# Pairing the probability-times-V products of the causal attention loop, with second transposed-probability buffers and two column slots in the output PSUM bank

A Trainium2 kernel in raw Bass, reviewed for correctness before it was run.

## The reference

~~~python
import jax, jax.numpy as jnp
from jax import lax
import numpy as np
D_MODEL = 1024
BATCH = 1
SEQ = 1024
DEPTH = 1
N_MEM = 256
EPS = 1e-6
POOL_WINDOWS = (2, 4, 8, 16)
N_POOL_GROUPS = len(POOL_WINDOWS)
POOL_WIDTH = D_MODEL // 2
POOL_GC = POOL_WIDTH // N_POOL_GROUPS
FOX_HEADS = 8
FOX_DH = 64
FOX_WIDTH = FOX_HEADS * FOX_DH
Q_BLOCK = 128
GATE_WIDTH = 2 * D_MODEL
IN_SPLITS = (POOL_WIDTH, POOL_WIDTH + FOX_WIDTH, POOL_WIDTH + 2 * FOX_WIDTH,
             POOL_WIDTH + 3 * FOX_WIDTH, POOL_WIDTH + 3 * FOX_WIDTH + FOX_HEADS)
IN_COLS = POOL_WIDTH + 3 * FOX_WIDTH + FOX_HEADS + GATE_WIDTH
X_HEADS = 4
X_DH = 128
X_WIDTH = X_HEADS * X_DH
D_FF = ((8 * D_MODEL // 3 + 255) // 256) * 256
kernel_name = "hybrid_pool_fox_gated_block"
def rmsnorm(x, g):
    xf = x.astype(jnp.float32)
    y = xf * lax.rsqrt(jnp.mean(xf * xf, axis=-1, keepdims=True) + EPS)
    return (y * g.astype(jnp.float32)).astype(x.dtype)
def pool_mixer(u, pool_w, pool_scale):
    B, S, _ = u.shape
    uf = u.astype(jnp.float32)
    cs = jnp.cumsum(uf, axis=1)
    t = jnp.arange(S)
    outs = []
    for g, w in enumerate(POOL_WINDOWS):
        sl = slice(g * POOL_GC, (g + 1) * POOL_GC)
        cs_g = cs[..., sl]
        shifted = jnp.pad(cs_g, ((0, 0), (w, 0), (0, 0)))[:, :S]
        cnt = jnp.minimum(t + 1, w).astype(jnp.float32)[None, :, None]
        outs.append((cs_g - shifted) / cnt - uf[..., sl])
    d = jnp.stack(outs, axis=2).astype(u.dtype)
    y = jnp.einsum('bsgc,gcd->bsgd', d, pool_w).reshape(B, S, POOL_WIDTH)
    return y * pool_scale
def forgetting_attention(q, k, v, f_logit):
    B, S, H, dh = q.shape
    q = q.transpose(0, 2, 1, 3)
    k = k.transpose(0, 2, 1, 3)
    v = v.transpose(0, 2, 1, 3)
    c = jnp.cumsum(jax.nn.log_sigmoid(f_logit.astype(jnp.float32)), axis=1).transpose(0, 2, 1)
    scale = dh ** -0.5
    outs = []
    for i in range(S // Q_BLOCK):
        q0, q1 = i * Q_BLOCK, (i + 1) * Q_BLOCK
        qb = q[:, :, q0:q1]
        kp, vp, cp = k[:, :, :q1], v[:, :, :q1], c[:, :, :q1]
        s = jnp.einsum('bhqd,bhkd->bhqk', qb, kp).astype(jnp.float32) * scale
        s = s + c[:, :, q0:q1, None] - cp[:, :, None, :]
        mask = (q0 + jnp.arange(Q_BLOCK))[:, None] >= jnp.arange(q1)[None, :]
        s = jnp.where(mask[None, None], s, -1e30)
        p = jax.nn.softmax(s, axis=-1).astype(v.dtype)
        outs.append(jnp.einsum('bhqk,bhkd->bhqd', p, vp))
    o = jnp.concatenate(outs, axis=2)
    return o.transpose(0, 2, 1, 3).reshape(B, S, H * dh)
def memory_cross_attention(h, mem_n, w_xq, w_xkv, w_xo):
    B, S, _ = h.shape
    M = mem_n.shape[1]
    q = (h @ w_xq).reshape(B, S, X_HEADS, X_DH)
    kv = (mem_n @ w_xkv).reshape(B, M, 2, X_HEADS, X_DH)
    k, v = kv[:, :, 0], kv[:, :, 1]
    s = jnp.einsum('bshd,bmhd->bhsm', q, k).astype(jnp.float32) * (X_DH ** -0.5)
    p = jax.nn.softmax(s, axis=-1).astype(v.dtype)
    o = jnp.einsum('bhsm,bmhd->bshd', p, v).reshape(B, S, X_WIDTH)
    return o @ w_xo
def setup_inputs(seed: int = 0) -> dict:
    key = jax.random.key(seed)
    ks = jax.random.split(key, 24)
    f32 = jnp.float32
    def nrm(k, shape, fan_in):
        return jax.random.normal(k, shape, f32) * (fan_in ** -0.5)
    def gain(k, shape):
        return 1.0 + 0.05 * jax.random.normal(k, shape, f32)
    L = DEPTH
    return {
        "x": jax.random.normal(ks[0], (BATCH, SEQ, D_MODEL), f32),
        "mem": jax.random.normal(ks[1], (BATCH, N_MEM, D_MODEL), f32),
        "norm_mix_g": gain(ks[2], (L, D_MODEL)),
        "w_in": nrm(ks[3], (L, D_MODEL, IN_COLS), D_MODEL),
        "b_forget": 3.0 + 0.5 * jax.random.normal(ks[4], (L, FOX_HEADS), f32),
        "b_gate": 0.02 * jax.random.normal(ks[5], (L, GATE_WIDTH), f32),
        "pool_w": nrm(ks[6], (L, N_POOL_GROUPS, POOL_GC, POOL_GC), POOL_GC),
        "pool_scale": gain(ks[7], (L, POOL_WIDTH)),
        "w_pool_out": nrm(ks[8], (L, POOL_WIDTH, D_MODEL), POOL_WIDTH),
        "w_fox_out": nrm(ks[9], (L, FOX_WIDTH, D_MODEL), FOX_WIDTH),
        "w_out": nrm(ks[10], (L, D_MODEL, D_MODEL), D_MODEL),
        "norm_x_g": gain(ks[11], (L, D_MODEL)),
        "norm_mem_g": gain(ks[12], (L, D_MODEL)),
        "w_xq": nrm(ks[13], (L, D_MODEL, X_WIDTH), D_MODEL),
        "w_xkv": nrm(ks[14], (L, D_MODEL, 2 * X_WIDTH), D_MODEL),
        "w_xo": nrm(ks[15], (L, X_WIDTH, D_MODEL), X_WIDTH),
        "norm_ffn_g": gain(ks[16], (L, D_MODEL)),
        "w_ffn_in": nrm(ks[17], (L, D_MODEL, 2 * D_FF), D_MODEL),
        "w_ffn_out": nrm(ks[18], (L, D_FF, D_MODEL), D_FF),
        "norm_final_g": gain(ks[19], (D_MODEL,)),
    }
def reference(x, mem, norm_mix_g, w_in, b_forget, b_gate, pool_w, pool_scale,
              w_pool_out, w_fox_out, w_out, norm_x_g, norm_mem_g, w_xq, w_xkv, w_xo,
              norm_ffn_g, w_ffn_in, w_ffn_out, norm_final_g):
    B, S, D = x.shape
    for l in range(DEPTH):
        h = rmsnorm(x, norm_mix_g[l])
        proj = h @ w_in[l]
        u_pool, q, k, v, f_logit, g_logit = jnp.split(proj, IN_SPLITS, axis=-1)
        y_pool = pool_mixer(u_pool, pool_w[l], pool_scale[l]) @ w_pool_out[l]
        y_fox = forgetting_attention(q.reshape(B, S, FOX_HEADS, FOX_DH),
                                     k.reshape(B, S, FOX_HEADS, FOX_DH),
                                     v.reshape(B, S, FOX_HEADS, FOX_DH),
                                     f_logit + b_forget[l]) @ w_fox_out[l]
        gates = jax.nn.sigmoid(g_logit + b_gate[l])
        g_pool, g_fox = gates[..., :D], gates[..., D:]
        x = x + (g_pool * y_pool + g_fox * y_fox) @ w_out[l]
        hx = rmsnorm(x, norm_x_g[l])
        mem_n = rmsnorm(mem, norm_mem_g[l])
        x = x + memory_cross_attention(hx, mem_n, w_xq[l], w_xkv[l], w_xo[l])
        hf = rmsnorm(x, norm_ffn_g[l])
        gu = hf @ w_ffn_in[l]
        gt, up = gu[..., :D_FF], gu[..., D_FF:]
        x = x + (jax.nn.silu(gt) * up) @ w_ffn_out[l]
    return rmsnorm(x, norm_final_g)
_drawn_inputs = setup_inputs
def setup_inputs(seed=0):
    import zlib
    import numpy as np
    out = dict(_drawn_inputs(seed))
    spreads = {}
    factors = {'b_gate': 8.0, 'norm_x_g': 8.0, 'norm_mem_g': 7.502, 'norm_ffn_g': 8.0}
    for name, (base, spread) in spreads.items():
        noise = np.random.default_rng([zlib.crc32(name.encode()), seed]).standard_normal(out[name].shape)
        drawn = base * np.exp(spread * noise) if base else spread * noise
        out[name] = __import__('jax').numpy.asarray(drawn.astype(out[name].dtype))
    for name, factor in factors.items():
        out[name] = (out[name] * factor).astype(out[name].dtype)
    return out
~~~

## The kernel before

This version passed the check below.

Parts that the change does not touch are left out, as marked.

~~~python
from contextlib import ExitStack
import concourse.bass as bass
from concourse import mybir
FP32 = mybir.dt.float32
F32R = mybir.dt.float32r
BF16 = mybir.dt.bfloat16
ALU = mybir.AluOpType
ACT = mybir.ActivationFunctionType
AX = mybir.AxisListType.X
P = 128
S = 1024
D = 1024
T = S // P
KD = D // P
HALF = 512
EPS = 1e-6
WINDOWS = (2, 4, 8, 16)
NG = len(WINDOWS)
PAD = 16
POOL_W = D // 2
HEADS, DH = 8, 64
PAIRS = HEADS // 2
FOX_W = HEADS * DH
MEM = 256
XH, XDH = 4, 128
XW = XH * XDH
DFF = ((8 * D // 3 + 255) // 256) * 256
NJ = DFF // (2 * P)
MASKED = -1e30
HIGHEST = 3e38
RAWS, SLOTS = 2, 3
F_ROWS = 32
L_COLS = HEADS * S // P
POOL_SPLITS = (0,2,4,6,)
COL_Q = POOL_W
COL_K = COL_Q + FOX_W
COL_V = COL_K + FOX_W
COL_F = COL_V + FOX_W
COL_G = COL_F + HEADS
C_PO = 0
C_FO = C_PO + 4
C_WO = C_FO + 4
C_XK = C_WO + 8
C_XV = C_XK + 4
C_XQ = C_XV + 4
C_XO = C_XQ + 4
C_FF = C_XO + 4
N_CHUNKS = C_FF
XT_MEM, XT_CROSS = 0, 2
XO_ORDER = [(t, n) for half in range(2) for n in range(2) for t in range(4 * half, 4 * half + 4)]
XO_ADDED = {tn: 2 * T + i + 1 for i, tn in enumerate(XO_ORDER)}
XO_OUT = {tn: 2 * (T - 1) + i + 1 for i, tn in enumerate(XO_ORDER)}
N_X, N_MEM, N_CROSS, N_FFN, N_OUT = 0, T, T + 2, 2 * T + 2, 3 * T + 2
OPS = ("B11", "B21", "B22", "T3", "T1", "T2", "T4")
P1, P2, P3, P7, P5, P6, P4 = range(7)
PAIRS_F = 2 * NJ
ORDER = ([(0, P1), (0, P2), (1, P1), (1, P2)] + [(0, q) for q in range(2, 7)] + [(1, q) for q in range(2, 7)]
         + [(g, q) for g in range(2, PAIRS_F) for q in range(7)])
NTH = {gq: n for n, gq in enumerate(ORDER)}
N_PROD = len(ORDER)
RING = 10
LEAD = 7
S_AT = (0, 5, 3, 4, 1, 6, 2)
LAST = (4, 5, 6, 7, 0, 1, 2, 3)
PROD2 = 7
STEPS = PROD2 * NJ
GROUPS = ((0, 4), (4, 8), (8, 11))
SLOTS2 = 4
BANKS2 = ((2, 3, 4, 6), (0, 1, 5, 7))
T_AT = ("B11", "B22", "B12", "B12", "B11", "B12", "B21")
def evictions():
    at, n = {}, 0
    for g, q in ORDER:
        for what in {P2: ("C11",), P6: ("U2", "U3", "U4", "C22", "C12"), P4: ("C21",)}.get(q, ()):
            n += 1
            at[what, g] = n
    return at
EV = evictions()
EV2_OPS = (4, 4, 4, 20, 4, 8, 4)
EV2 = [sum(EV2_OPS[:i + 1]) for i in range(PROD2)]
EV2_TOKEN = [EV2[4] + 2 * (i + 1) for i in range(4)] + [EV2[5] + i + 1 for i in range(4)]
FREED = {P2: "C11", P3: "C12", P7: "U3", P5: "C22", P6: "U2", P4: "C21"}
NF = 16
PAIR_COL = ([COL_G + 2 * P * i for i in range(4)] + [COL_G + D, 0, 2 * P, COL_G + D + 2 * P, COL_G + D + 4 * P]
            + [COL_V, COL_V + 2 * P, COL_Q, COL_K, COL_Q + 2 * P, COL_K + 2 * P, COL_G + D + 6 * P])
GATE_OF = {0: 0, 1: 2, 2: 4, 3: 6, 4: 8, 7: 10, 8: 12, 15: 14}
U_PAIRS, V_PAIRS, QK0, QK_REST = (5, 6), (9, 10), (11, 12), (13, 14)
LAST_PAIR = NF - 1
STEADY = (P1, P2, P3, P6, P5, P7, P4)
EARLY = 4
STAGE = ([(g, q) for g in range(EARLY) for q in (P1, P2)]
         + [(0, P3), (0, P5), (0, P6), (0, P7), (1, P3), (1, P5), (1, P6), (0, P4), (1, P7), (1, P4)]
         + [(g, q) for g in (2, 3) for q in (P3, P6, P5, P7, P4)]
         + [(g, q) for g in range(EARLY, LAST_PAIR) for q in STEADY] + [(LAST_PAIR, q) for q in (P1, P2, P6)])
DEFER = (P7, P4, P5, P3)
ORDER1 = STAGE + [(LAST_PAIR, q) for q in DEFER]
NTH1 = {gq: n for n, gq in enumerate(ORDER1)}
N_STAGE, N_FRONT = len(STAGE), len(ORDER1)
RING1 = 6
LEAD1 = 4
QUADS = ("C11", "C12", "C21", "C22")
UNIT_SEQ = ([(q, t) for q in ("B11", "B21", "B22", "T1") for t in range(4)] + [("T3", 0), ("T3", 1)]
            + [("T2", t) for t in range(4)] + [("T3", 2), ("T3", 3)] + [("T4", t) for t in range(4)])
FIRST_UNITS = (0, 1, 4, 2, 3, 5, 6, 7)
UNITS_AFTER = {2: (8, 9), 3: (10, 11), 4: (12, 13), 5: (14, 15), 6: (16, 17), 7: (18, 19), 8: (20, 21), 9: (22, 23),
               12: (24, 25), 13: (26, 27)}
UNITS_FOR = {(0, P1): 4, (0, P2): 8, (0, P3): 12, (0, P5): 16, (0, P6): 22, (0, P7): 24, (0, P4): 28}
SPLITS_IN = {0: (3, 4), 1: (), 2: (5,), 3: (6,), 4: (7,), 5: (8,), 6: (9,), 7: (10, 11), 9: (12,), 10: (13, 14), 11: (15,), 12: (16,), 13: (17,), 19: (), 20: (23, 24)}
SPLIT_AT = {5: 0, 7: 1, 12: 2, 18: 3, 23: 4, 28: 5, 32: 6}
FIRST_FILL = (2, 2, 2, 2, 1, 0, 1, 1, 1, 0, 1, 0, 1, 0, 1, 1, 1, 1, 2, 1, 1, 1, 1, 0)
NEXT_FILL = ((0, 2, 1, 1, 2, 2, 1, 2) + (1, 2, 1, 1, 2, 2, 2, 2, 2, 2, 1, 1, 1, 1, 1, 2)
             + (1, 4, 2, 2, 2, 2, 2, 2, 2, 2, 1, 1, 1, 1, 1, 3))
DEFER_DONE = {0: 0, 1: 1, 4: 2, 7: 3}
MIXED_IN = {8: (0, 1), 9: (2, 3), 10: (4, 5, 6), 11: (7,)}
FILL = [0]
for part in range(8 * T):
    FILL.append(FILL[-1] + (FIRST_FILL + NEXT_FILL)[part])
GATED_IN = {part: v for part in range(24, 8 * T) for v in range(16) if FILL[part] <= 24 + 4 * v + 3 < FILL[part + 1]}
SPLIT_HI = {1: (0, 0, 1), 2: (0, 1, 2), 3: (1, 0, 1), 4: (1, 1, 2), 5: (2, 0, 2), 6: (3, 0, 2)}
MIX_BANK = (3, 7, 1)
# ... lines 121 to 124 left out
def front_counts():
    copied, summed, stored, signed = {}, {}, {}, {}
    nc_, ns_, ng_ = 0, 0, 0
    for n, (g, q) in enumerate(STAGE):
# ... lines 129 to 131 left out
        for what in summed_at(g, q):
            ns_ += 1
            summed[what, g] = ns_
            if g in GATE_OF and g != LAST_PAIR and what in QUADS:
                ng_ += 1
                signed[what, g] = ng_
    for i in range(4):
        n = 0
        for g in range(NF):
            if g in GATE_OF or g in QK_REST or (g in QK0 and i >= 2):
                n += 1
                stored[i, g] = n
    return copied, summed, stored, signed
FX, FEV, FST, FSIG = front_counts()
def front_bank(g, q):
    if g < EARLY:
        return {P2: 4 + g % 2, P3: 4 + 2 * (g % 2), P5: 5 + 2 * (g % 2), P4: 4 + 2 * (g % 2)}.get(q, g)
    x, y, z, w = front_banks(g)
    return {P1: x, P6: x, P7: x, P2: y, P4: y, P3: z, P5: w}[q]
def front_banks(g):
    return (2, 3, 6, 7) if g % 2 else (0, 1, 4, 5)
def front_unit(u):
    q, t = UNIT_SEQ[u]
    return q, t, u if u < 8 else 6 + u % 2 if u < 24 else (0, 5)[u % 2]
def unit_count(u):
    return FIRST_UNITS.index(u) + 1 if u < 8 else u + 1
def build(nc, x, mem, norm_mix_g, w_in, b_forget, b_gate, pool_w, pool_scale, w_pool_out,
          w_fox_out, w_out, norm_x_g, norm_mem_g, w_xq, w_xkv, w_xo, norm_ffn_g, w_ffn_in,
          w_ffn_out, norm_final_g, out):
    x2, mem2, out2 = x[0], mem[0], out[0]
    w_in, w_out, w_xq, w_xkv, w_xo = w_in[0], w_out[0], w_xq[0], w_xkv[0], w_xo[0]
    w_pool_out, w_fox_out, pool_w = w_pool_out[0], w_fox_out[0], pool_w[0]
    w_ffn_in, w_ffn_out = w_ffn_in[0], w_ffn_out[0]
    gate_dram = nc.dram_tensor("gate_dram", [2 * KD, P, S], FP32).ap()
    qk_dram = nc.dram_tensor("qk_dram", [6, P, S], FP32).ap()
    d_dram = nc.dram_tensor("d_dram", [NG, P, S], FP32).ap()
    f_dram = nc.dram_tensor("f_dram", [2, HEADS, S], FP32).ap()
    negc_dram = nc.dram_tensor("negc_dram", [HEADS, S], FP32).ap()
    xr_dram = nc.dram_tensor("xr_dram", [T, P, D], FP32).ap()
    hs_dram = nc.dram_tensor("hs_dram", [NJ, P, 7, HALF], FP32).ap()
    ctx = ExitStack()
    with ctx:
        def keep(name, shape, dt=FP32):
            return ctx.enter_context(nc.sbuf_tensor(name, shape, dt))
        def place(name, kb, shape, dt=FP32):
            with ExitStack() as st:
                if kb:
                    st.enter_context(nc.sbuf_tensor(f"under_{name}", [P, int(kb * 256)], FP32))
                return st.enter_context(nc.sbuf_tensor(name, shape, dt))
# ... lines 181 to 205 left out
        mask_b = keep("mask_b", [P, 2 * P], BF16)
        x_t = [place(f"x_t{i}", kb, [P, D]) for i, kb in enumerate((64, 68, 72, 76, 80, 84, 172, 156))]
        tok_f = place("tok_f", 160, [P, 4, HALF])
        junk_a = place("junk_a", 180, [P, D])
        front_kb = {"T3": 0, "T4": 16, "T1": 32, "B22": 48, "B11": 88, "B21": 120, "T2": 136}
        h_hi = {q: place(f"h_hi_{q}", kb, [P, 4, HALF], F32R) for q, kb in front_kb.items()}
        h_lo = {q: place(f"h_lo_{q}", kb + 8, [P, 4, HALF], F32R) for q, kb in front_kb.items()}
        s_sum1 = place("s_sum1", 104, [P, 4, HALF])
        raw_f = [place(f"raw_f{i}", 112 + 4 * i, [P, 4, 2 * P]) for i in range(2)]
# ... lines 215 to 217 left out
        u2_last = place("u2_last", 182, [P, HALF])
        p1_t, u2_t, u3_t = (place(f"{name}_t", kb, [P, HALF]) for name, kb in (("p1", 176), ("u2", 178), ("u3", 180)))
        f_raw = place("f_raw", 182, [P, 2 * KD, HEADS])
        f_w = place("f_w", 168, [P, 2 * KD, F_ROWS + HEADS], F32R)
# ... lines 222 to 226 left out
        u_sb = place("u_sb", 64, [P, NG, PAD + S])
        win = [place(f"win{i}", kb, [P, PAD + S]) for i, kb in enumerate((80.25, 160))]
        pooled = [place(f"pooled{i}", 164.25 + 4 * i, [P, S]) for i in range(2)]
        v_sb = place("v_sb", 64, [P, T, FOX_W])
        d_hi = place("d_hi", 0, [P, NG, S], F32R)
        d_lo = place("d_lo", 16, [P, NG, S], F32R)
        d_in_sb = place("d_in_sb", 16, [P, NG, S])
        pw_sb = place("pw_sb", 14, [P, NG, P])
        qk_first = place("qk_first", 148, [P, 2, HALF])
        qk_st = place("qk_st", 32, [P, 2, HALF])
        g_st = place("g_st", 36, [P, 2, HALF])
        za = [place(f"za{m}", kb, [P, S]) for m, kb in enumerate((40, 44, 48, 52, 56, 60, 32, 180))]
        q1 = [[place(f"q1_{i}{a}", (160, 88)[i] + 4 * a, [P, S], F32R) for a in range(2)] for i in range(2)]
        q2 = [[place(f"q2_{i}{a}", ((168, 172), (96, 176))[i][a], [P, S], F32R) for a in range(2)] for i in range(2)]
        k1 = [[place(f"k1_{i}{a}", (80, 100)[i] + 4 * a, [P, S], F32R) for a in range(2)] for i in range(2)]
        negc = [place(f"negc{i}", kb, [P, S]) for i, kb in enumerate((112, 116, 108))]
        prob = [place(f"prob{i}", 120 + 8 * i, [P, 2, S]) for i in range(2)]
        prob_t = place("prob_t", 136, [P, 2, S])
        o_sb = place("o_sb", 144, [P, PAIRS, S])
        gf = [place(f"gf{m}", 4 * m, [P, S]) for m in range(KD)]
        o_kb = (160, 168, 80, 64)
        o_hi = [place(f"o_hi{p}", kb, [P, S], F32R) for p, kb in enumerate(o_kb)]
        o_lo = [place(f"o_lo{p}", kb + 4, [P, S], F32R) for p, kb in enumerate(o_kb)]
        z_hi = place("z_hi", 96, [P, KD, S], F32R)
        z_lo = place("z_lo", 128, [P, KD, S], F32R)
        xr = place("xr", 64, [P, T, D])
        gain = place("gain", 168, [P, D])
        mem_in = place("mem_in", 24, [P, 2, D])
        xn_m = place("xn_m", 160, [P, 2, D])
        mt_hi = place("mt_hi", 32, [P, KD, MEM], F32R)
        mt_lo = place("mt_lo", 40, [P, KD, MEM], F32R)
        xk_hi = place("xk_hi", 0, [P, XH, MEM], F32R)
        xk_lo = place("xk_lo", 4, [P, XH, MEM], F32R)
        xv_hi = place("xv_hi", 8, [P, 2, XW], F32R)
# ... lines 261 to 278 left out
        op_kb = {"B11": 96, "B21": 112, "B22": 128, "T3": 0, "T1": 32, "T2": 48, "T4": 64}
        hf_hi = {q: place(f"hf_hi_{q}", kb, [P, 4, HALF], F32R) for q, kb in op_kb.items()}
        hf_lo = {q: place(f"hf_lo_{q}", kb + 8, [P, 4, HALF], F32R) for q, kb in op_kb.items()}
        raw_p = [place(f"raw_p{i}", 168 + 4 * i, [P, 4, 2 * P]) for i in range(2)]
        w_sum = place("w_sum", 24, [P, 4, HALF])
        late_hi = [place(f"late_hi{i}", kb, [P, HALF], F32R) for i, kb in enumerate((16, 20, 160, 164))]
        late_lo = [place(f"late_lo{i}", kb + 2, [P, HALF], F32R) for i, kb in enumerate((16, 20, 160, 164))]
        gbuf = place("gbuf", 80, [P, 4, HALF])
        p1_sb = [place(f"p1_sb{i}", 88 + 2 * i, [P, HALF]) for i in range(2)]
# ... lines 288 to 291 left out
        quad_kb = {"B11": 96, "B22": 118, "B12": 32, "B21": 54}
        wq = {q: place(f"wq_{q}", kb, [P, NJ, HALF]) for q, kb in quad_kb.items()}
        s2_hi = [place(f"s2_hi{i}", 4 * i, [P, HALF], F32R) for i in range(SLOTS2)]
        s2_lo = [place(f"s2_lo{i}", 4 * i + 2, [P, HALF], F32R) for i in range(SLOTS2)]
# ... lines 296 to 303 left out
        ps = ctx.enter_context(nc.psum_tensor("ps", [P, 8, HALF], FP32))
        def two(b):
            return ps[:, b:b + 2, :].rearrange("p b n -> p (b n)")
        def sem(name):
            return ctx.enter_context(nc.semaphore(name))
# ... lines 309 to 314 left out
        xn_ready, xt_done, xt_hi, xt_lo = sem("xn_ready"), sem("xt_done"), sem("xt_hi"), sem("xt_lo")
        f_copied, f_ev, f_signed, def_ev = sem("f_copied"), sem("f_ev"), sem("f_signed"), sem("def_ev")
        c_stored = [sem(f"c_stored_{q}") for q in QUADS]
        f_w_in, f_w_step, f_moved = sem("f_w_in"), sem("f_w_step"), sem("f_moved")
        f_step, negc_stored, t3_ready = sem("f_step"), sem("negc_stored"), sem("t3_ready")
# ... lines 320 to 329 left out
        sc_done, sc_biased, exp_ready, inv_ready, prob_ready = (
            sem("sc_done"), sem("sc_biased"), sem("exp_ready"), sem("inv_ready"), sem("prob_ready"))
        pt_done, pt_copied, pv_done, pv_copied, o_hi_ready, o_lo_ready = (
            sem("pt_done"), sem("pt_copied"), sem("pv_done"), sem("pv_copied"), sem("o_hi_ready"),
            sem("o_lo_ready"))
        mem_loaded, gain_row_in, ones_set, gain_spread, mix_gain = (sem("mem_loaded"), sem("gain_row_in"), sem("ones_set"),
                                                                    sem("gain_spread"), sem("mix_gain"))
# ... lines 337 to 371 left out
            if k < C_XV:
                return cols(w_xkv, (k - C_XK) * P)
            if k < C_XQ:
                return rows(w_xkv, 2 * (k - C_XV), XW)
            if k < C_XO:
                return cols(w_xq, (k - C_XQ) * P)
            if k < C_FF:
                n, r = divmod(k - C_XO, 2)
                return rows(w_xo, 2 * r, n * HALF)
            raise ValueError(k)
        block = ctx.enter_context(nc.Block())
        def half_of(h):
            return slice(h * HALF, (h + 1) * HALF)
        def tile_of(t):
            return slice(t * P, (t + 1) * P)
        slot_hi = [w_hi[(C_XO + 1 + i // 2) % SLOTS][:, half_of(i % 2)] for i in range(6)] + [t[:, :] for t in late_hi]
        slot_lo = [w_lo[(C_XO + 1 + i // 2) % SLOTS][:, half_of(i % 2)] for i in range(6)] + [t[:, :] for t in late_lo]
        front_hi = [w_hi[i // 2][:, half_of(i % 2)] for i in range(RING1)]
        front_lo = [w_lo[i // 2][:, half_of(i % 2)] for i in range(RING1)]
        def front_raw(g, half):
            return raw_f[half] if g % 2 == 0 else w_raw[half][:, :].rearrange("p (k n) -> p k n", n=2 * P)
        def front_operand(g, q):
            if g in (2, 3) and q in (P1, P2):
                return e_raw[g - 2][0 if q == P1 else 1][:, :, :]
            if q in (P1, P2, P4):
                return front_raw(g, 0 if q == P1 else 1)[:, :, P:] if q == P4 else front_raw(g, 0 if q == P1 else 1)[:, :, 0:P]
            return by_k(s_sum1[:, {P7: 0, P6: 1, P3: 2, P5: 3}[q], :])
        def front_source(u):
            q, t, bank = front_unit(u)
            if u < 8:
                return x_t[t][:, half_of(u // 4)]
# ... lines 403 to 438 left out
        def _(sp):
# ... lines 440 to 462 left out
            def store_c(g, what):
                i = QUADS.index(what)
                if (i, g) not in FST:
                    return
                if g == LAST_PAIR and what != "C11":
                    sp.wait_ge(def_ev, {"C21": 2, "C22": 3, "C12": 4}[what])
                elif g in GATE_OF and g != LAST_PAIR:
                    sp.wait_ge(f_signed, FSIG[what, g])
                else:
                    sp.wait_ge(f_ev, FEV[what, g])
                sp.dma_start(stored_row(g, i), c_first[:, g, :] if g < EARLY and i == 0 else c_st[:, i, :]).then_inc(c_stored[i], 16)
            def store_d(g):
                sp.wait_ge(d_ready, g + 1)
# ... lines 476 to 502 left out
            for g in (2, 3):
                load_front(g + 2)
                for what in ("C12", "C22", "C21"):
                    store_c(g, what)
            for g in range(EARLY, LAST_PAIR):
                store_c(g, "C11")
                if g + 2 < NF:
# ... lines 510 to 515 left out
            def load_qk(p, r):
# ... lines 517 to 522 left out
                else:
                    for s in range(4):
                        sp.wait_ge(c_stored[s], 16 * FST[s, QK_REST[1]])
                    sp.wait_ge(prod_done, N_STAGE)
                sp.dma_start((qk_first if p == 1 else qk_st)[:, i, :], qk_dram[3 * which + p - 1][:, half_of(h)]).then_inc(qk_in[i], 16)
# ... lines 528 to 536 left out
            for u in range(PAIRS * T + 1):
# ... lines 538 to 560 left out
                if u == PAIRS * T:
                    sp.wait_ge(w_used, C_FO)
                    for i in range(4):
                        sp.wait_ge(c_stored[i], 16 * FST[i, LAST_PAIR])
                    for m in range(KD):
                        sp.dma_start(gf[m][:], gate_dram[KD + m]).then_inc(gf_in[m // 4], 16)
# ... lines 567 to 628 left out
        def _(pool):
# ... lines 630 to 707 left out
            pool.wait_ge(negc_stored, 16)
            pool.wait_ge(op_lo, NTH1[LAST_PAIR - 1, P4] + 1)
            load_negc(0)
            load_negc(1)
            pool.wait_ge(f_ev, FEV["C11", LAST_PAIR])
            pool.wait_ge(s_sum, 4 * NF)
            for a in range(2):
# ... lines 715 to 847 left out
        def _(act):
# ... lines 849 to 885 left out
            def qk_hi_of(p, r, src, a0=0, a1=2):
                which, h = divmod(r, 2)
                for a in range(a0, a1):
                    own, other = slice(a * DH, (a + 1) * DH), slice((1 - a) * DH, (2 - a) * DH)
                    if which == 0:
                        nc.scalar.activation(q1[p % 2][a][other, half_of(h)], src[own, :], ACT.Copy,
                                             scale=DH ** -0.5).then_inc(qk_hi, 1)
                    nc.scalar.activation((k1 if which else q1)[p % 2][a][own, half_of(h)], src[own, :], ACT.Copy,
                                         scale=1.0 if which else DH ** -0.5).then_inc(qk_hi, 1)
            def quadrant_ready(g, q):
                if g == LAST_PAIR or not summed_at(g, q):
                    return
                what = summed_at(g, q)[-1]
# ... lines 899 to 920 left out
            for n, (g, q) in enumerate(STAGE):
# ... lines 922 to 926 left out
                if q == P6:
                    act.wait_ge(prod_done, n + 1)
                    if g:
                        act.wait_ge(f_ev, FEV["C12", g - 1])
                    nc.scalar.activation((u2_last if g == LAST_PAIR else u2_t)[:], ps[:, front_bank(g, q), :],
                                         ACT.Copy).then_inc(f_copied, 1)
                if q == P7:
# ... lines 934 to 937 left out
                if q == P1 and g - 1 in V_PAIRS:
# ... lines 939 to 941 left out
                    for i in range(4):
                        act.wait_ge(vt_done, 4 * (g - 1 - V_PAIRS[0]) + i + 1)
                        r, h = divmod(i, 2)
                        c0 = 2 * P * (g - 1 - V_PAIRS[0]) + r * P
                        nc.scalar.activation(v_sb[:, 4 * h:4 * h + 4, c0:c0 + P], by_k(ps[:, front_banks(g - 1)[i], :]),
                                             ACT.Copy).then_inc(v_copied, 1)
                for u in UNITS_AFTER.get(n, ()):
# ... lines 949 to 974 left out
                    act.wait_ge(f_step, 13)
                    act.dma_start(f_dram[1].rearrange("h (c n) -> (h c) n", n=L_COLS), l_d[:]).then_inc(f_w_in, 16)
                if (g, q) == (4, P3):
                    act.wait_ge(f_w_in, 64)
                    act.dma_start(f_d[:], f_dram[1]).then_inc(f_w_in, 16)
                for m in splits_in(n):
                    front_hi_of(m)
                if n == 40:
                    act.wait_ge(consts_set, 7)
                    nc.scalar.activation(ident_b[:, 0:P], ident[:], ACT.Copy).then_inc(consts_set, 1)
                    nc.scalar.activation(mask_b[:, 0:P], mask[:], ACT.Copy).then_inc(consts_set, 1)
                if n == 0:
                    front_square(7)
            def pv_copy(v):
                act.wait_ge(pv_done, v + 1)
                if v == 2 * T:
                    for s in range(4):
                        act.wait_ge(c_stored[s], 16 * FST[s, LAST_PAIR])
                nc.scalar.activation(o_sb[:, v // T, tile_of(v % T)], ps[:, 6, 0:P], ACT.Copy).then_inc(pv_copied, 1)
            def o_hi_of(p):
                act.wait_ge(pv_copied, T * (p + 1))
                nc.scalar.activation(o_hi[p][:], o_sb[:, p, :], ACT.Copy).then_inc(o_hi_ready, 1)
            for u in range(PAIRS * T + 1):
                p, i = divmod(u, T)
                if u == PAIRS * T:
                    split_hi(SPLIT_AT[u])
                if u >= 2:
                    pv_copy(u - 2)
                groups = list(enumerate(groups_of((u - 1) % T))) if u else []
                def copy_groups(part):
                    for g, (a, j0, n) in part:
                        act.wait_ge(pt_done, groups_before(u - 1) + g + 1)
                        nc.scalar.activation(prob_t[:, a, j0 * P:(j0 + n) * P], ps[:, 4 + g % 2, 0:n * P],
                                             ACT.Copy).then_inc(pt_copied, 1)
                copy_groups(groups[:2])
                if u < PAIRS * T:
                    n = (i + 1) * P
                    for a in range(2):
                        act.wait_ge(sc_biased, 2 * u + a + 1)
                        nc.scalar.activation(prob[u % 2][:, a, 0:n], prob[u % 2][:, a, 0:n], ACT.Exp,
                                             bias=neg_max[:, u % 2, a:a + 1], scale=-1.0,
                                             accum_out=prob_sum[:, u % 2, a:a + 1]).then_inc(exp_ready, 1)
                copy_groups(groups[2:])
                for m in MIXED_IN.get(u, ()):
                    g, h = divmod(m, 2)
                    act.wait_ge(mix_done, m + 1)
                    nc.scalar.activation(d_hi[:, g, half_of(h)], ps[:, MIX_BANK[m % 3], :], ACT.Copy,
                                         scale=ps_scale[:, g:g + 1]).then_inc(mix_hi, 1)
# ... lines 1023 to 1028 left out
                if u in (27, 28, 29):
                    o_hi_of(u - 27)
            pv_copy(PAIRS * T - 1)
            o_hi_of(PAIRS - 1)
            for m in (6, 7):
# ... lines 1034 to 1221 left out
        def _(dve):
# ... lines 1223 to 1258 left out
            def front_unit_lo(u):
                q, t, bank = front_unit(u)
                dve.wait_ge(unit_hi, u + 1)
                if u == 24:
                    dve.wait_ge(c_stored[0], 16 * EARLY)
                minus_hi(h_lo[q][:, :, tile_of(t)], by_k(ps[:, bank, :]), h_hi[q][:, :, tile_of(t)], unit_lo)
            def front_lo_of(n):
                dve.wait_ge(op_hi, n + 1)
                minus_hi(by_k(front_lo[n % RING1]), front_operand(*ORDER1[n]), by_k(front_hi[n % RING1]), op_lo)
            def quadrant_free(g, i):
# ... lines 1269 to 1273 left out
                if before:
                    dve.wait_ge(c_stored[i], 16 * FST[i, before[-1]])
            def front_evict(n, g, q):
                y, z, w = (ps[:, front_bank(g, b), :] for b in (P2 if q == P2 else P4, P3, P5))
# ... lines 1278 to 1333 left out
            LOG_AT = {(3, P3): 0, (3, P5): 1, (3, P4): 2, (4, P5): 3}
# ... lines 1335 to 1353 left out
            POOL_AT = {(7, P2): (0, 0), (7, P6): (1, 0), (7, P5): (1, 1), (8, P1): (2, 0), (8, P2): (2, 1), (8, P3): (2, 2),
                       (8, P5): (3, 0), (8, P7): (3, 1), (8, P4): (3, 2), (9, P1): (3, 3)}
            LESS_AT = {(7, P3): 0, (7, P7): 1, (8, P6): 2, (9, P2): 3}
# ... lines 1357 to 1432 left out
            def last_pair(d):
                dve.wait_ge(prod_done, N_STAGE + d + 1)
                bank = ps[:, 7, :]
                if d == 0:
                    dve.wait_ge(f_copied, FX["u2", LAST_PAIR])
                    nc.vector.tensor_tensor(u3_t[:], bank, u2_last[:], ALU.add).then_inc(def_ev, 1)
                if d == 1:
                    dve.wait_ge(def_ev, 1)
                    quadrant_free(LAST_PAIR, 2)
                    nc.vector.tensor_tensor(c_st[:, 2, :], u3_t[:], bank, ALU.subtract).then_inc(def_ev, 1)
                if d == 2:
                    quadrant_free(LAST_PAIR, 3)
                    nc.vector.tensor_tensor(c_st[:, 3, :], bank, u3_t[:], ALU.add).then_inc(def_ev, 1)
                if d == 3:
                    quadrant_free(LAST_PAIR, 1)
                    nc.vector.tensor_tensor(c_st[:, 1, :], bank, u2_last[:], ALU.add).then_inc(def_ev, 1)
            def pool_gated(v):
                c, h = divmod(v, 2)
# ... lines 1451 to 1814 left out
        def _(pe):
# ... lines 1816 to 1823 left out
            def tokens_by(n, k0, x_hi, x_lo, first, last_chunk, bank_free, turns=0, done=None, after=None,
# ... lines 1825 to 1827 left out
                for t in order:
# ... lines 1829 to 1835 left out
                    elif last_chunk:
                        last.then_inc(done or bank_out, 1)
                    if after:
                        after(t)
# ... lines 1840 to 1870 left out
            def forget_products():
# ... lines 1872 to 1874 left out
                for h in range(2):
                    ops = ("B22", "T3") if h else ("B11", "B21")
                    for n, (part, x, j) in enumerate((part, x, j) for part in range(2) for x in range(2) for j in range(4)):
                        last = nc.tensor.matmul(ps[0:F_ROWS + HEADS, 5 * h, :], f_w[:, KD * h + 4 * part + j, :],
                                                (h_lo if x else h_hi)[ops[part]][:, j, :], start=n == 0, stop=n == 15)
                last.then_inc(f_moved, 1)
            def v_transposes(g):
                pe.wait_ge(f_ev, FEV["C21", g])
                for i in range(4):
                    for t in range(4):
                        last = nc.tensor.transpose(ps[:, front_banks(g)[i], tile_of(t)], c_st[:, i, tile_of(t)], ident[:])
                    last.then_inc(vt_done, 1)
            pe.wait_ge(gain_row_in, 16)
            pe.wait_ge(ones_set, 1)
            for h in range(2):
                nc.tensor.matmul(ps[:, 6 + h, :], ones_row[:], gain_row[:, half_of(h)],
                                 start=True, stop=True).then_inc(gain_spread, 1)
            pe.wait_ge(consts_set, 5)
            for u in FIRST_UNITS[:5]:
                front_unit_of(u)
            for n, (g, q) in enumerate(STAGE):
# ... lines 1896 to 1939 left out
                if n == 0:
                    front_product(n, front_bank(g, q), 0, 2)
                    pe.wait_ge(small_in, 32)
                    pe.wait_ge(mix_gain, 2)
                    nc.tensor.transpose(ps[:, 7, 0:2 * KD + NG], small_rows[:],
                                        ident[0:2 * KD + NG, 0:2 * KD + NG]).then_inc(small_turned, 1)
                    for u in FIRST_UNITS[5:]:
# ... lines 1947 to 1956 left out
            def fill(f):
                if f < 16:
                    d, k = divmod(f, 4)
                    if k == 0:
                        pe.wait_ge(op_lo, N_STAGE + d + 1)
                        if d:
                            pe.wait_ge(def_ev, d)
                    front_product(N_STAGE + d, 7, k, k + 1)
                elif f < 24:
# ... lines 1966 to 1969 left out
                    if m == 1:
                        pe.wait_ge(def_ev, 4)
                    elif m >= 3:
                        pe.wait_ge(mix_lo, m - 2)
                    nc.tensor.matmul(ps[:, MIX_BANK[m % 3], :], pw_sb[:, g, :], d_in_sb[:, g, half_of(h)],
                                     start=True, stop=True).then_inc(mix_done, 1)
                else:
# ... lines 1977 to 1980 left out
                        pe.wait_ge(lo_ready, n + 1)
                        if v == 0:
                            pe.wait_ge(mix_lo, 2 * NG)
                        else:
                            pe.wait_ge(za_done, v)
                    w = slice(2 * P * k + (c % 2) * P, 2 * P * k + (c % 2 + 1) * P)
                    last = mm3(ps[:, 7, :], w_hi[n % SLOTS][:, w], w_lo[n % SLOTS][:, w],
                               d_hi[:, k, half_of(h)], d_lo[:, k, half_of(h)], k == 0, k == 3)
                    if k == 3:
                        last.then_inc(po_done if v % 4 < 3 else w_used, 1)
            def beside(u, part):
                for f in range(FILL[2 * u + part], FILL[2 * u + part + 1]):
                    fill(f)
            def values(v):
                pe.wait_ge(pt_copied, groups_before(v + 1))
                if v:
                    pe.wait_ge(pv_copied, v)
                for j in range(v % T + 1):
                    for a in range(2):
                        hc = (2 * (v // T) + a) * DH
                        last = nc.tensor.matmul(ps[a * DH:(a + 1) * DH, 6, 0:P], v_sb[:, j, hc:hc + DH],
                                                prob_t[:, a, tile_of(j)], start=j == 0, stop=j == v % T)
                last.then_inc(pv_done, 1)
            def transposed(v, groups):
                for g, (a, j0, n) in groups:
                    if g >= 2:
                        pe.wait_ge(pt_copied, groups_before(v) + g - 1)
                    for j in range(j0, j0 + n):
                        last = nc.tensor.transpose(ps[:, 4 + g % 2, tile_of(j - j0)], prob[v % 2][:, a, tile_of(j)], ident[:])
                    last.then_inc(pt_done, 1)
            beside(0, 0)
            pe.wait_ge(consts_set, 9)
            pe.wait_ge(q2_zeroed, 2)
            pe.wait_ge(f_ev, FEV["C11", LAST_PAIR])
            pe.wait_ge(f_copied, FX["u2", LAST_PAIR])
            pe.wait_ge(v_copied, 8)
            for u in range(PAIRS * T + 1):
# ... lines 2018 to 2020 left out
                if u < PAIRS * T:
# ... lines 2022 to 2024 left out
                    for a in range(2):
# ... lines 2026 to 2028 left out
                            pe.wait_ge(sc_biased, 2 * (u - 1) + a + 1)
                        q1a, k1a, q2a = q1[p % 2][a], k1[p % 2][a], q2[p % 2][a]
                        for c in range(0, i + 1, 4):
                            n = min(4, i + 1 - c)
                            keys = slice(c * P, (c + n) * P)
                            dst = ps[:, 2 * a + c // 4, 0:n * P]
                            diagonal = c + n == i + 1
                            nc.tensor.matmul(dst, q1a[:, tile_of(i)], k1a[:, keys], start=True, stop=False)
                            last = nc.tensor.matmul(dst, q2a[:, tile_of(i)], k1a[:, keys], start=False, stop=not diagonal)
                            if diagonal:
                                last = nc.tensor.matmul(dst[:, (n - 1) * P:], ident_b[:, 0:P], mask_b[:, 0:P], start=False, stop=True)
                        last.then_inc(sc_done, 1)
                if u and i == 0 and u < PAIRS * T:
                    beside(u, 0)
                if u:
                    if u >= 2:
                        values(u - 2)
                    pe.wait_ge(prob_ready, 2 * u)
                    transposed(v, groups[:2])
                if i and u < PAIRS * T:
                    beside(u, 0)
                if u and i == 0 and u < PAIRS * T:
                    beside(u, 1)
                transposed(v, groups[2:])
                if (u == 0 or i) and u < PAIRS * T:
                    beside(u, 1)
            def fox_group(j, c, h, k0, k1):
                n = C_FO + j
                for k in range(k0, k1):
                    w = slice(2 * P * k + c * P, 2 * P * k + (c + 1) * P)
                    last = mm3(ps[:, y_bank(c, h, j), :], w_hi[n % SLOTS][:, w], w_lo[n % SLOTS][:, w],
                               o_hi[k][:, half_of(h)], o_lo[k][:, half_of(h)], k == 0, k == 3)
# ... lines 2061 to 2063 left out
            pe.wait_ge(lo_ready, C_FO + 1)
            pe.wait_ge(o_lo_ready, PAIRS - 1)
            for c in range(2):
                for h in range(2):
                    fox_group(0, c, h, 0, 3)
                if c == 0:
                    values(PAIRS * T - 1)
            pe.wait_ge(o_lo_ready, PAIRS)
            for c in range(2):
                for h in range(2):
                    fox_group(0, c, h, 3, 4)
            pe.wait_ge(pv_copied, PAIRS * T)
            pe.wait_ge(za_done, 2 * KD)
            for j in range(1, 4):
# ... lines 2078 to 2137 left out
            def scores(h, half):
                pe.wait_ge(xq_lo_ready, 2 * h + half + 1)
                if h or half:
                    pe.wait_ge(xs_exp, 4 * (2 * h + half))
                for q in range(4):
# ... lines 2143 to 2146 left out
            def xpt(h, half):
                pe.wait_ge(xp_ready, 8 * h + 4 * half + 4)
                if h or half:
                    pe.wait_ge(xpt_lo_ready, 2 * h + half)
                for m in range(2):
                    for t in range(4):
                        last = nc.tensor.transpose(ps[:, 4 + m, tile_of(t)], xp[:, 4 * half + t, tile_of(m)], ident[:])
                last.then_inc(xpt_done, 1)
            def xpv(h, half):
# ... lines 2156 to 2316 left out
_INS = ["x", "mem", "norm_mix_g", "w_in", "b_forget", "b_gate", "pool_w", "pool_scale", "w_pool_out", "w_fox_out",
        "w_out", "norm_x_g", "norm_mem_g", "w_xq", "w_xkv", "w_xo", "norm_ffn_g", "w_ffn_in", "w_ffn_out", "norm_final_g"]
def kernel(**inputs):
# ... lines 2320 to 2324 left out
    for name in _INS:
        a = np.ascontiguousarray(inputs[name])
        arrays[f"in_{name}"] = a
        args.append(nc.dram_tensor(f"in_{name}", a.shape, mybir.dt.from_np(a.dtype), kind="ExternalInput").ap())
    args.append(nc.dram_tensor("out_x", (1, S, D), FP32, kind="ExternalOutput").ap())
# ... lines 2330 to 2332 left out
~~~

## The change

From unit 9 onward the tensor engine issues the P·V products of two query blocks back to back on even trips, instead of one per trip. Odd units keep their transposed probabilities in extra 4 KiB buffers, `odd_t`, laid over regions that are idle at that stage, while even units keep `prob_t`. The output bank 6 is split into two 128-column slots chosen by `v % 2`, so the second product need not wait for the copy of the first. The `c_stored` wait that protected the reused SBUF regions moves to trip 10, and new waits are added at trips 10 and 30.

~~~diff
--- before.py
+++ after.py
@@ -61,8 +61,9 @@
 RING = 10
 LEAD = 7
 S_AT = (0, 5, 3, 4, 1, 6, 2)
 LAST = (4, 5, 6, 7, 0, 1, 2, 3)
+PAIRED = 9
 PROD2 = 7
 STEPS = PROD2 * NJ
 GROUPS = ((0, 4), (4, 8), (8, 11))
 SLOTS2 = 4
@@ -152,8 +153,12 @@
     return (2, 3, 6, 7) if g % 2 else (0, 1, 4, 5)
 def front_unit(u):
     q, t = UNIT_SEQ[u]
     return q, t, u if u < 8 else 6 + u % 2 if u < 24 else (0, 5)[u % 2]
+def values_in(u):
+    if u < PAIRED + 2:
+        return (u - 2,) if u >= 2 else ()
+    return (u - 3, u - 2) if u % 2 == 0 and u > PAIRED + 2 else ()
 def unit_count(u):
     return FIRST_UNITS.index(u) + 1 if u < 8 else u + 1
 def build(nc, x, mem, norm_mix_g, w_in, b_forget, b_gate, pool_w, pool_scale, w_pool_out,
           w_fox_out, w_out, norm_x_g, norm_mem_g, w_xq, w_xkv, w_xo, norm_ffn_g, w_ffn_in,
@@ -241,8 +246,9 @@
         k1 = [[place(f"k1_{i}{a}", (80, 100)[i] + 4 * a, [P, S], F32R) for a in range(2)] for i in range(2)]
         negc = [place(f"negc{i}", kb, [P, S]) for i, kb in enumerate((112, 116, 108))]
         prob = [place(f"prob{i}", 120 + 8 * i, [P, 2, S]) for i in range(2)]
         prob_t = place("prob_t", 136, [P, 2, S])
+        odd_t = {kb: place(f"odd_t{kb}", kb, [P, S]) for kb in (156, 180, 108, 144)}
         o_sb = place("o_sb", 144, [P, PAIRS, S])
         gf = [place(f"gf{m}", 4 * m, [P, S]) for m in range(KD)]
         o_kb = (160, 168, 80, 64)
         o_hi = [place(f"o_hi{p}", kb, [P, S], F32R) for p, kb in enumerate(o_kb)]
@@ -383,8 +389,12 @@
         def half_of(h):
             return slice(h * HALF, (h + 1) * HALF)
         def tile_of(t):
             return slice(t * P, (t + 1) * P)
+        def turned(v, a):
+            if v % 2 == 0 or v < PAIRED:
+                return prob_t[:, a, :]
+            return odd_t[((156, 180), (108, 180), (108, 144))[(v >= 3 * T) + (v >= 29)][a]]
         slot_hi = [w_hi[(C_XO + 1 + i // 2) % SLOTS][:, half_of(i % 2)] for i in range(6)] + [t[:, :] for t in late_hi]
         slot_lo = [w_lo[(C_XO + 1 + i // 2) % SLOTS][:, half_of(i % 2)] for i in range(6)] + [t[:, :] for t in late_lo]
         front_hi = [w_hi[i // 2][:, half_of(i % 2)] for i in range(RING1)]
         front_lo = [w_lo[i // 2][:, half_of(i % 2)] for i in range(RING1)]
@@ -986,26 +996,29 @@
                 if n == 0:
                     front_square(7)
             def pv_copy(v):
                 act.wait_ge(pv_done, v + 1)
-                if v == 2 * T:
-                    for s in range(4):
-                        act.wait_ge(c_stored[s], 16 * FST[s, LAST_PAIR])
-                nc.scalar.activation(o_sb[:, v // T, tile_of(v % T)], ps[:, 6, 0:P], ACT.Copy).then_inc(pv_copied, 1)
+                nc.scalar.activation(o_sb[:, v // T, tile_of(v % T)], ps[:, 6, tile_of(v % 2)], ACT.Copy).then_inc(pv_copied, 1)
             def o_hi_of(p):
                 act.wait_ge(pv_copied, T * (p + 1))
                 nc.scalar.activation(o_hi[p][:], o_sb[:, p, :], ACT.Copy).then_inc(o_hi_ready, 1)
             for u in range(PAIRS * T + 1):
                 p, i = divmod(u, T)
                 if u == PAIRS * T:
                     split_hi(SPLIT_AT[u])
-                if u >= 2:
-                    pv_copy(u - 2)
+                for v in values_in(u):
+                    pv_copy(v)
+                if u == PAIRED + 1:
+                    act.wait_ge(def_ev, 4)
+                    for s in range(4):
+                        act.wait_ge(c_stored[s], 16 * FST[s, LAST_PAIR])
+                if u == 30:
+                    act.wait_ge(o_lo_ready, 1)
                 groups = list(enumerate(groups_of((u - 1) % T))) if u else []
                 def copy_groups(part):
                     for g, (a, j0, n) in part:
                         act.wait_ge(pt_done, groups_before(u - 1) + g + 1)
-                        nc.scalar.activation(prob_t[:, a, j0 * P:(j0 + n) * P], ps[:, 4 + g % 2, 0:n * P],
+                        nc.scalar.activation(turned(u - 1, a)[:, j0 * P:(j0 + n) * P], ps[:, 4 + g % 2, 0:n * P],
                                              ACT.Copy).then_inc(pt_copied, 1)
                 copy_groups(groups[:2])
                 if u < PAIRS * T:
                     n = (i + 1) * P
@@ -1992,15 +2005,15 @@
                 for f in range(FILL[2 * u + part], FILL[2 * u + part + 1]):
                     fill(f)
             def values(v):
                 pe.wait_ge(pt_copied, groups_before(v + 1))
-                if v:
-                    pe.wait_ge(pv_copied, v)
+                if v >= 2:
+                    pe.wait_ge(pv_copied, v - 1)
                 for j in range(v % T + 1):
                     for a in range(2):
                         hc = (2 * (v // T) + a) * DH
-                        last = nc.tensor.matmul(ps[a * DH:(a + 1) * DH, 6, 0:P], v_sb[:, j, hc:hc + DH],
-                                                prob_t[:, a, tile_of(j)], start=j == 0, stop=j == v % T)
+                        last = nc.tensor.matmul(ps[a * DH:(a + 1) * DH, 6, tile_of(v % 2)], v_sb[:, j, hc:hc + DH],
+                                                turned(v, a)[:, tile_of(j)], start=j == 0, stop=j == v % T)
                 last.then_inc(pv_done, 1)
             def transposed(v, groups):
                 for g, (a, j0, n) in groups:
                     if g >= 2:
@@ -2040,10 +2053,10 @@
                         last.then_inc(sc_done, 1)
                 if u and i == 0 and u < PAIRS * T:
                     beside(u, 0)
                 if u:
-                    if u >= 2:
-                        values(u - 2)
+                    for e in values_in(u):
+                        values(e)
                     pe.wait_ge(prob_ready, 2 * u)
                     transposed(v, groups[:2])
                 if i and u < PAIRS * T:
                     beside(u, 0)
~~~

## The check

The check is the build for the chip, then a run in the instruction-level simulator with its race detector on. The run must end, and the outputs must be finite and agree with the reference within bounds. The ways it can end:

A. it passes
B. a data race: two accesses to the same memory (SBUF, PSUM or DRAM) that nothing orders, a PSUM bank conflict among them
C. a semaphore race: a wait that different increments can meet, or an increment or clear that is not ordered with a wait and can change what the wait sees
D. deadlock or hang: instructions wait on each other for ever, whether the build finds the cycle, the simulator stops, or the run times out
E. NaN or inf turns up in an output or on the way
F. wrong values: finite, but they differ from the reference by more than the check allows
G. a read of memory that was never written or still holds another tile's data, or an access out of bounds
H. the build refuses the kernel: no space, an operand or instruction that the hardware rules do not allow, or a check of the builder such as low-precision accumulation
I. the chip stops the program with an error

## The review, before the run

**Coverage of units.** `values_in` gives v=0..8 at u=2..10, nothing at u=11, (9,10) at u=12, and so on to (29,30) at u=32. `values(PAIRS * T - 1)` then does 31. Each unit runs once on PE and once in `pv_copy`, in the same order. Safe.

**`prob_t` / `odd_t` reuse.** ACT writes unit u-1 at trip u, after that trip's `pv_copy` calls.
- v=11 goes to `odd_t` at u=12, after `pv_copy(9)` has waited on `pv_done`.
- v=12 goes to `prob_t` at u=13, after unit 10 was consumed at u=12.

Safe.

**SBUF overlays of `odd_t`.**
- 156 KB is the last quarter of `o_sb` and, judging by the moved wait, part of `c_st`. The wait at u=10 on `c_stored` comes before the first write. `pv_copy(24)` waits `pv_done` 25, which is after `values(23)`.
- 180 KB holds `u3_t` and `u2_last`, closed by `def_ev` 4. It is later `za[7]`, whose first product ends with fill 83 at u=30 part 1. PE issues that after `values(27)`.
- 108 KB is `negc[2]`. If heads rotate over the three slots, its last use is head 5, in pair 2.
- 144 KB is `o_sb[:, 0]`, guarded by `act.wait_ge(o_lo_ready, 1)` at u=30.

The SP store order and the DVE low-part order are not shown. The deferred products end at u=7, so the earlier wait at u=10 looks reachable.

**PSUM bank 6.** `values(v)` now waits only `pv_copied, v - 1`, which means unit v-2 has been copied. At u=12, `values(10)` writes columns 0:128 while `pv_copy(9)` reads columns 128:256. Both use the same bank and the same partitions, and nothing orders them. The Trainium skill's PSUM page says two engines in one bank and quadrant collide even at disjoint columns. Column slots are therefore not a legal double buffer.

**PSUM banks 4 and 5 (least trusted).** `transposed` waits only for `if g >= 2`. Groups 0 and 1 of a unit overwrite the banks that held groups 2 and 3 of the previous unit, with no wait of their own. Before the change, `values(u - 2)` ran just ahead on every trip from u=2. Its `pe.wait_ge(pt_copied, groups_before(v + 1))` proved that all copies of unit u-2 had finished. On odd trips from 11, `values_in(u)` is empty and that wait is gone.

The remaining guard is `pe.wait_ge(prob_ready, 2 * u)`. It follows the exp of unit u-1. ACT orders its trip u-1 as `copy_groups(groups[:2])`, then Exp, then `copy_groups(groups[2:])`. So `prob_ready` covers groups 0 and 1 of unit u-2 and not groups 2 and 3.

With numbers:
- u=11 and u=13: units 9 and 11 have 2 and 4 key tiles per head, so two groups each. These are covered.
- u=15: unit 13 has six key tiles per head. A bank holds four, so it has four groups. Groups 2 and 3 are copied after exp(14). PE at u=15 waits `sc_biased` and `prob_ready` 30, then writes groups 0 and 1 of unit 14 into banks 4 and 5. ACT may still be reading groups 2 and 3 of unit 13 there.
- u=17, 23, 25 and 31 repeat it. At u=17 the exp of unit 16 is short, and PE issues groups 2 and 3 of unit 15 late in trip 16. Real overlap is likely.

The fills between these points wait on `lo_ready` and `za_done`. None of the visible waits covers the group 2 and 3 copies. The shown code has no other `pt_copied` wait on this path.

**Accumulation bits.** The start of `values(10)` clears bits, not data, and the group of `values(9)` is already closed. Values are safe apart from the race.

**Deadlock.** `values(10)` needs `pv_copied` 9, met at u=10, and `pt_copied` through unit 10, met at u=11. `values(31)` needs `pv_copied` 30, met at u=32. No cycle found.

**Shapes and space.** `odd_t` is [P, S] fp32 and ends at 184 KB, as `za[7]` already does. `turned(v, a)` slices agree between writer and reader.

Chances: A 5%, B 88%, C 1%, D 3%, E 0.5%, F 1%, G 1%, H 0.5%, I 0%.

Forecast: B

## The result

The version failed with a data race.

~~~text
PsumBankConflict: PSUM bank conflict (core 0): Activation READ(ps) and the earlier PE WRITE(ps) both use PSUM bank 6, partitions 0-31, and nothing orders them: the earlier instruction is PE instruction #1796 and engine Activation is only synchronized with PE instructions through #1791. Two engines may not access one 2048-byte PSUM bank within the same 32-partition quadrant at the same time, reads included and whether or not their bytes overlap (here partitions 0-63 on PE and 0-127 on Activation): the bank is one single-ported RAM per partition and the hardware does not arbitrate. On trn2 the NEFF runs to completion and NRT reports TRAINIUM_NC_ERROR_TYPE_PSUM_COLLISION (NRT_EXEC_COMPLETED_WITH_ERR, code 1004), a colliding read can return corrupted data and a colliding Activation or DVE write is mostly dropped; measured for every pairing of a PE write, an Activation read or write and a DVE read or write in one block, clean across quadrants and across banks. Order the two with a semaphore wait, or put them on different banks. (neuron-cc's scheduler fences such pairs, in a pass concourse does not run; Tile serializes the accesses to each PSUM bank.)
Prior Instruction I-9492 :  PE Matmult out=[dt.float32@ps_set+3072:[[4096, 64], [1, 128]]] in=[dt.float32@prob_t_set+256:[[2048, 128], [1, 128]], dt.float32@v_sb_set+1152:[[4096, 128], [1, 64]]] start_tensor_calc=False stop_tensor_calc=True tile_size=(128, 64) tile_position=(0, 0) 
Current Instruction I-2522 : ACT Activation wait:S[pv_done]>=10 out=[dt.float32@o_sb_set+1152:[[4096, 128], [1, 128]]] in=[dt.float32@ps_set+3200:[[4096, 128], [1, 128]], 0, 1, 0] func=ActivationFunctionType.Copy  update:S[pv_copied]++1
~~~

## The repair

A later version passed the same check. Against the failing version:

~~~diff
--- before.py
+++ after.py
@@ -990,19 +990,19 @@
                 for m in splits_in(n):
                     front_hi_of(m)
                 if n == 40:
                     act.wait_ge(consts_set, 7)
                     nc.scalar.activation(ident_b[:, 0:P], ident[:], ACT.Copy).then_inc(consts_set, 1)
                     nc.scalar.activation(mask_b[:, 0:P], mask[:], ACT.Copy).then_inc(consts_set, 1)
                 if n == 0:
                     front_square(7)
             def pv_copy(v):
-                act.wait_ge(pv_done, v + 1)
+                act.wait_ge(pv_done, v + 1 + (v % 2 if PAIRED <= v < PAIRS * T - 2 else 0))
                 nc.scalar.activation(o_sb[:, v // T, tile_of(v % T)], ps[:, 6, tile_of(v % 2)], ACT.Copy).then_inc(pv_copied, 1)
             def o_hi_of(p):
                 act.wait_ge(pv_copied, T * (p + 1))
                 nc.scalar.activation(o_hi[p][:], o_sb[:, p, :], ACT.Copy).then_inc(o_hi_ready, 1)
             for u in range(PAIRS * T + 1):
                 p, i = divmod(u, T)
                 if u == PAIRS * T:
                     split_hi(SPLIT_AT[u])
                 for v in values_in(u):
@@ -2000,29 +2000,29 @@
                     last = mm3(ps[:, 7, :], w_hi[n % SLOTS][:, w], w_lo[n % SLOTS][:, w],
                                d_hi[:, k, half_of(h)], d_lo[:, k, half_of(h)], k == 0, k == 3)
                     if k == 3:
                         last.then_inc(po_done if v % 4 < 3 else w_used, 1)
             def beside(u, part):
                 for f in range(FILL[2 * u + part], FILL[2 * u + part + 1]):
                     fill(f)
             def values(v):
                 pe.wait_ge(pt_copied, groups_before(v + 1))
-                if v >= 2:
-                    pe.wait_ge(pv_copied, v - 1)
+                if v:
+                    pe.wait_ge(pv_copied, v - (PAIRED < v and v % 2 == 0))
                 for j in range(v % T + 1):
                     for a in range(2):
                         hc = (2 * (v // T) + a) * DH
                         last = nc.tensor.matmul(ps[a * DH:(a + 1) * DH, 6, tile_of(v % 2)], v_sb[:, j, hc:hc + DH],
                                                 turned(v, a)[:, tile_of(j)], start=j == 0, stop=j == v % T)
                 last.then_inc(pv_done, 1)
             def transposed(v, groups):
                 for g, (a, j0, n) in groups:
-                    if g >= 2:
+                    if groups_before(v) + g >= 2:
                         pe.wait_ge(pt_copied, groups_before(v) + g - 1)
                     for j in range(j0, j0 + n):
                         last = nc.tensor.transpose(ps[:, 4 + g % 2, tile_of(j - j0)], prob[v % 2][:, a, tile_of(j)], ident[:])
                     last.then_inc(pt_done, 1)
             beside(0, 0)
             pe.wait_ge(consts_set, 9)
             pe.wait_ge(q2_zeroed, 2)
             pe.wait_ge(f_ev, FEV["C11", LAST_PAIR])
             pe.wait_ge(f_copied, FX["u2", LAST_PAIR])
~~~

## Which parts matter

Each of these was run through the same check:

- only the part of the repair at lines 999 to 999 (from `act.wait_ge(pv_done, v + 1)`) of the failing version: failed with a data race ("PsumBankConflict: PSUM bank conflict (core 0): PE WRITE(ps) and the earlier Activation READ(ps) both use PSUM bank 4, partitions 0-31, and nothing orders them: the earlier instruction is Activation instruction #370 and engine PE is only synchronized with Activation instructions through #369. Two engines may not access one 2048-byte PSUM bank within the same 32-partition quadrant at the same time, reads included and whether or not their bytes overlap (here partitions 0-127 on Activation and 0-127 on PE): the bank is one single-ported RAM per partition and")
- only the part of the repair at lines 2009 to 2010 (from `if v >= 2:`) of the failing version: failed with a data race, as before
- only the part of the repair at lines 2019 to 2019 (from `if g >= 2:`) of the failing version: failed with a data race, as before
- the repair without its part at lines 999 to 999 (from `act.wait_ge(pv_done, v + 1)`) of the failing version: failed with a data race, as before
- the repair without its part at lines 2009 to 2010 (from `if v >= 2:`) of the failing version: passed the check
- the repair without its part at lines 2019 to 2019 (from `if g >= 2:`) of the failing version: failed with a data race ("PsumBankConflict: PSUM bank conflict (core 0): PE WRITE(ps) and the earlier Activation READ(ps) both use PSUM bank 4, partitions 0-31, and nothing orders them: the earlier instruction is Activation instruction #370 and engine PE is only synchronized with Activation instructions through #369. Two engines may not access one 2048-byte PSUM bank within the same 32-partition quadrant at the same time, reads included and whether or not their bytes overlap (here partitions 0-127 on Activation and 0-127 on PE): the bank is one single-ported RAM per partition and")

## Why

**Two missing orders.** The runs show two independent faults, both PSUM bank conflicts between PE and ACT. The check stopped on the first.

**Bank 6, the reported one.** The message decodes by offset.
- The ACT instruction waits `S[pv_done]>=10`, so it is `pv_copy(9)`. It reads `ps_set+3200`, which is 6·512 + 128: bank 6, columns 128:256. Its output `o_sb_set+1152` is 1·1024 + 128, again unit 9.
- The PE matmul writes `ps_set+3072`, bank 6, columns 0:128. It reads `prob_t_set+256`, key tile 2 of head 0, and `v_sb_set+1152` is 2·512 + 128, key tile 2 of pair 1. It has `stop_tensor_calc=True`, so j = v % T = 2 and this is the last head-0 product of `values(10)`.

Both belong to trip u=12, where `values_in(12)` is (9, 10). PE runs `values(9)`, whose last matmul raises `pv_done` to 10, and goes on to `values(10)`. That call waits for `pt_copied` through unit 10, which ACT meets in trip 11, and for `pv_copied, v - 1`, here 9, which means units 0 to 8 were copied. ACT starts `pv_copy(9)` at `pv_done` 10. No wait puts one before the other. The slots `tile_of(v % 2)` separate the columns, but both lie in one bank and the same quadrants.

**Banks 4 and 5.** With only line 999 repaired, the check stops on a PE write and an earlier ACT read of bank 4. `transposed` waited only `if g >= 2`. Groups 0 and 1 had relied on `values(u - 2)`, called just before them on each trip from u=2, whose `pt_copied` wait covered every copy of unit u-2. On odd trips from 11, `values_in(u)` is empty. What remains in view is `prob_ready`. Its increments are not shown, but by its count it appears to vouch for ACT as far as the exp of unit u-1. ACT issues that exp before `copy_groups(groups[2:])` of unit u-2. PE being synchronized through ACT instruction #369, one short of the read at #370, fits this. The message does not name the trip. By the group counts it would be u=15, after unit 13's four groups, but `groups_of` is among the lines left out.

**The repair.**
- Line 999 makes the copy of an odd unit from 9 to 29 wait for `pv_done` v+2, so it reads only after its even partner has been computed. This adds real order. Without it the check fails as before.
- Line 2019 changes the test to `groups_before(v) + g >= 2`, so groups 0 and 1 also wait on the copies that last read banks 4 and 5. This too adds real order. Without it the bank 4 conflict returns.
- Lines 2009 to 2010 are not needed: the repair without them passes, and alone they change nothing. They keep `v - 1` for even v from 10 on. For the other units the `pt_copied` wait in `values` already implies the stricter count: ACT copies unit v at trip v+1, after that trip's `pv_copy` calls, and those have reached unit v-1 for v ≤ 9 and for odd v.

So lines 999 and 2019 are each required and together enough. The `odd_t` overlays, the moved `c_stored` wait, the added `def_ev` wait and the wait at u=30 are untouched by the passing version.

Restoring `pv_copied, v` inside `values` should also order bank 6, at the cost of the back-to-back pair (not run).

## On a chip

Yes, probably: the Trainium skill's PSUM page reports that a TensorE write and a ScalarE read of one bank and quadrant at the same time raise `PSUM_COLLISION` (status 1004) even at disjoint columns, and that the read mostly returns wrong data. By the code, an ACT already waiting on `pv_done` 10 starts its copy just as PE enters `values(10)`, since unit 10's copies precede that wait in ACT's order, so a real overlap is likely. No chip run is shown.

## The review in hindsight

The review was right, and found both faults that the runs later separated. The deciding step for the reported one was "At u=12, `values(10)` writes columns 0:128 while `pv_copy(9)` reads columns 128:256." It put real unit numbers, 9 and 10, on the two sides of the relaxed wait and applied the bank-and-quadrant rule, not a byte-overlap rule. That matches the tool's two instructions unit for unit.

For banks 4 and 5 the deciding step was to ask what else the removed call had been ordering: "On odd trips from 11, `values_in(u)` is empty and that wait is gone." It then placed the exp between the two `copy_groups` calls to show that `prob_ready` falls short.

The ranking is open to question, though both faults were real. The review named banks 4 and 5 as least trusted, though that case leans on waits partly out of view and by its own count begins at u=15. The bank 6 conflict comes three trips earlier, and the waits on both of its sides are printed.

## What to carry to other kernels

When a PSUM bank is split into column slots to double-buffer it, the unit of ordering is still the bank and quadrant: the reader of one slot must be ordered against the writer of the other. When a call is moved or skipped on some trips, list every wait inside it and find which later accesses relied on those waits; here a skipped `values` call took away the wait that groups 0 and 1 in two other banks had relied on. After the first reported race is cured, look for a second, because the check stops at the first.
